# A change to a kernel

A Trainium2 kernel in Tile. Each change is traced through the code before it is run; then its result is given, and at the end why.

## The inputs

From the reference program:

~~~python
D_MODEL = 2048
BATCH = 1
SEQ = 256
DEPTH = 1
CTX_LEN = 256
GRID_W = 64
N_DIR = 2
MIX_WIDTH = D_MODEL
GLA_HEADS = 4
GLA_WIDTH = MIX_WIDTH // 2
GLA_DV = GLA_WIDTH // GLA_HEADS
GLA_DK = GLA_DV // 2
GLA_LR = 16
GLA_NORMALIZER = 16.0
MLSTM_HEADS = 4
MLSTM_WIDTH = MIX_WIDTH - GLA_WIDTH
MLSTM_DV = MLSTM_WIDTH // MLSTM_HEADS
MLSTM_DK = MLSTM_DV // 2
CHUNK = 64
D_FF = 128 * ((8 * D_MODEL // 3 + 127) // 128)
CONV_K = 3
EPS = 1e-6
PROJ_SIZES = (GLA_HEADS * GLA_DK, GLA_HEADS * GLA_DK, GLA_WIDTH, GLA_WIDTH, GLA_LR,
              MLSTM_HEADS * MLSTM_DK, MLSTM_HEADS * MLSTM_DK, MLSTM_WIDTH, MLSTM_WIDTH,
              N_DIR * 2 * MLSTM_HEADS)
PROJ_WIDTH = sum(PROJ_SIZES)
PROJ_SPLITS = tuple(int(s) for s in np.cumsum(PROJ_SIZES)[:-1])
DEPTH_2 = 2
PLE_DIM = 256
POOL_EXPAND = 2
E_POOL = POOL_EXPAND * D_MODEL
POOL_WINDOWS = (2, 4, 8, 16)
N_POOL_GROUPS = len(POOL_WINDOWS)
G_POOL = E_POOL // N_POOL_GROUPS
N_HEADS = D_MODEL // 128
V_DIM = 128
def setup_inputs(seed=0):
    out = dict(first_inputs(seed))
    for name, value in second_inputs(seed + 1).items():
        if name != "x":
            out[name + "_2"] = value
    return out
def setup_inputs(seed=0):
    import zlib
    import numpy as np
    out = dict(_drawn_inputs(seed))
    spreads = {}
    factors = {'mlstm_g_norm': 3.092,
     'conv_b': 8.0,
     'post_norm_2': 2.855,
     'pool_scale_2': 3.519,
     'mla_q_norm_2': 6.518,
     'mla_kv_norm_2': 4.033,
     'ple_norm_2': 23.098}
    for name, (base, spread) in spreads.items():
        noise = np.random.default_rng([zlib.crc32(name.encode()), seed]).standard_normal(out[name].shape)
        drawn = base * np.exp(spread * noise) if base else spread * noise
        out[name] = __import__('jax').numpy.asarray(drawn.astype(out[name].dtype))
    for name, factor in factors.items():
        out[name] = (out[name] * factor).astype(out[name].dtype)
    return out
~~~

## The kernel

This version passes the check below. Parts that the changes do not touch are left out, as marked.

~~~python
import contextlib
import numpy as np
import concourse.bass as bass
import concourse.mybir as mybir
F32 = mybir.dt.float32
F32R = mybir.dt.float32r
I32 = mybir.dt.int32
AF = mybir.ActivationFunctionType
ALU = mybir.AluOpType
AX = mybir.AxisListType
PSUM = bass.MemoryType.PSUM
P = 128
D = 2048
T = 256
EPS = 1e-6
DFF = 5504
NFC = DFF // P
EPOOL = 4096
WINDOWS = (2, 4, 8, 16)
BIG = 1e30
OUTG = ((0, 512), (512, 512), (1024, 512), (1536, 256), (1792, 256))
NG = len(OUTG)
MODS = {"inputs": 1.0, "keys": 1.0, "values": 1.25, "gates": 0.75, "output": 0.5, "ffn": 0.15}
SIDE = {"keys": 1.0, "queries": 1.0, "values": 1.4, "gates": 1.6, "attention": 1.3}
AHEAD = 1000
URGENT = 1500
_CONST_COLS = {}
# ... lines 28 to 32 left out
    def put(name, a):
        nonlocal col
        a = np.asarray(a, np.float32)
        _CONST_COLS[name] = (col, col + a.shape[1])
        parts.append(a)
        col += a.shape[1]
# ... lines 39 to 52 left out
def _level_masks():
    i = np.arange(P)[:, None]
    j = np.arange(P)[None, :]
    m = [(i // (2 * s) == j // (2 * s)) & (i // s != j // s) for s in (1 << n for n in range(7))]
    return np.ascontiguousarray(np.concatenate(m, axis=1), dtype=np.float32)
CONSTS = _consts()
MASKS = _level_masks()
NCONST = CONSTS.shape[1]
class Stream:
    def __init__(self):
        self.gen, self.rate, self.due = None, 0.0, 0.0
    def set(self, gen, rate):
        self.drain()
        self.gen, self.rate, self.due = gen, rate, 0.0
    def step(self):
        if self.gen is not None and next(self.gen, None) is None:
            self.gen = None
        return self.gen is not None
    def tick(self):
        self.due += self.rate
        while self.due >= 1:
            self.due -= 1
            self.step()
    def drain(self):
        while self.step():
            pass
class Kern:
    def __init__(self, tc, a, dbg=None, stop=99):
        self.tc, self.nc, self.a = tc, tc.nc, a
        self.dbg = dbg or {}
        self.stop = stop
        self.uid = 0
        self.mods, self.side = Stream(), Stream()
        self.nacc, self.five = 0, False
    def nm(self, s="t"):
        self.uid += 1
        return f"{s}_{self.uid}"
    def b8(self, shape=(P, 2048), dt=F32):
        return self.pool.tile(list(shape), dt, tag="b8", bufs=14, name=self.nm("b8"))
    def t4(self, shape=(P, 1024), dt=F32):
        return self.pool.tile(list(shape), dt, tag="t4", bufs=4, name=self.nm("t4"))
    def t2(self, shape=(P, 512), dt=F32):
        return self.pool.tile(list(shape), dt, tag="t2", bufs=6, name=self.nm("t2"))
    def t1(self, shape=(P, 256), dt=F32):
        return self.pool.tile(list(shape), dt, tag="t1", bufs=6, name=self.nm("t1"))
    def sm(self, shape, dt=F32):
        return self.pool.tile(list(shape), dt, tag="sm", bufs=28, name=self.nm("sm"))
    def one(self, shape, tag):
        return self.pool.tile(list(shape), F32, tag=tag, bufs=1, name=self.nm(tag))
    def keep(self, shape, name, dt=F32):
        return self.pool.tile(list(shape), dt, tag=name, bufs=1, name=name)
    def acc(self):
        self.nacc += 1
        if self.five and self.nacc % 5 == 0:
            return self.psm()
        return self.psum.tile([P, 512], F32, tag="acc", bufs=4, name=self.nm("acc"))
    def ps(self):
        return self.psum.tile([P, 512], F32, tag="ps", bufs=3, name=self.nm("ps"))
    def psm(self):
        return self.psum.tile([P, 512], F32, tag="mod", bufs=1, name=self.nm("mod"))
    def tap(self, name, ap):
        if name in self.dbg:
            self.nc.sync.dma_start(self.dbg[name], ap.bitcast(F32) if ap.dtype == F32R else ap)
    def c(self, name):
        lo, hi = _CONST_COLS[name]
        return self.cst[:, lo:hi]
    def urgent(self, yes=True):
        return self.tc.high_priority(URGENT) if yes else contextlib.nullcontext()
    def load_raw(self, ap3, nk, ncol):
        raw = self.pool.tile([P, 1024], F32, tag="raw", bufs=4, name=self.nm("raw"))
        rv = raw[:, : nk * ncol].rearrange("p (k n) -> p k n", k=nk)
        self.nc.sync.dma_start(rv, ap3)
        return raw, rv
    def load_w(self, ap3, nk, ncol):
        n = nk * ncol
        raw, _ = self.load_raw(ap3, nk, ncol)
        wh, wl = self.split_w(raw, n)
        return (wh[:, :n].rearrange("p (k n) -> p k n", k=nk),
                wl[:, :n].rearrange("p (k n) -> p k n", k=nk))
    def split_w(self, raw, n):
        nc = self.nc
        wh = self.pool.tile([P, 1024], F32R, tag="wh", bufs=4, name=self.nm("wh"))
        wl = self.pool.tile([P, 1024], F32R, tag="wl", bufs=4, name=self.nm("wl"))
        with self.tc.high_priority(AHEAD):
            nc.scalar.copy(wh[:, :n], raw[:, :n])
            nc.vector.tensor_tensor(out=wl[:, :n], in0=raw[:, :n], in1=wh[:, :n].bitcast(F32), op=ALU.subtract)
        return wh, wl
    def units(self, w, c0, ncol, kts, nk=None):
        nk = nk or max(1, 1024 // ncol)
        kts = list(kts)
        for i in range(0, len(kts), nk):
            ks = kts[i:i + nk]
            self.tick()
            src = w[ks[0] * P:(ks[-1] + 1) * P, c0:c0 + ncol].rearrange("(k p) n -> p k n", p=P)
            wh, wl = self.load_w(src, len(ks), ncol)
            yield ks, wh, wl
    def tick(self):
        self.mods.tick()
        self.side.tick()
    def mm3(self, out, lh, ll, rh, rl, first, last):
        mm = self.nc.tensor.matmul
        mm(out, lh, rh, start=first, stop=False)
        mm(out, lh, rl, start=False, stop=False)
        mm(out, ll, rh, start=False, stop=last)
    def a_form(self, accs, xs, units, k_first, k_last, ncol=512, woff=0):
        for ks, wh, wl in units:
            for acc, (xh, xl) in zip(accs, xs):
                for i, kt in enumerate(ks):
                    self.mm3(acc, xh(kt), xl(kt), wh[:, i, woff:woff + ncol], wl[:, i, woff:woff + ncol],
                             kt == k_first, kt == k_last)
    def b_form(self, accs, xh, xl, units, k_first, k_last, offs=None):
        offs = offs or [i * P for i in range(len(accs))]
        for ks, wh, wl in units:
            for acc, o in zip(accs, offs):
                for i, kt in enumerate(ks):
                    self.mm3(acc, wh[:, i, o:o + P], wl[:, i, o:o + P], xh(kt), xl(kt),
                             kt == k_first, kt == k_last)
    def b2_form(self, accs, f, units, k_first, k_last):
        mm = self.nc.tensor.matmul
        for ks, wh, wl in units:
            for j, acc in enumerate(accs):
                o = slice(j * P, (j + 1) * P)
                for i, kt in enumerate(ks):
                    mm(acc, wh[:, i, o], f.both(kt), start=kt == k_first, stop=False)
                    mm(acc[:, :T], wl[:, i, o], f(kt)[0], start=False, stop=kt == k_last)
    def b2_group(self, w, c0, hx, n=4, kts=range(16)):
        accs = [self.acc() for _ in range(n)]
        kts = list(kts)
        self.b2_form(accs, hx, self.units(w, c0, n * P, kts), kts[0], kts[-1])
        return accs
    def join(self, out, acc):
        t = self.t1()
        self.nc.scalar.copy(t, acc[:, T:])
        self.nc.vector.tensor_tensor(out=out, in0=acc[:, :T], in1=t, op=ALU.add)
    def rstd(self, ss, n, cols=1, keep=None):
        nc = self.nc
        ms = self.sm([P, cols]) if keep is None else keep[:, :cols]
        nc.vector.tensor_scalar(out=ms, in0=ss, scalar1=1.0 / n, scalar2=EPS, op0=ALU.mult, op1=ALU.add)
        r = self.sm([P, cols])
        nc.gpsimd.tensor_tensor(out=r, in0=ms, in1=self.mhalf[:, :cols], op=ALU.pow)
        return r
    def sumsq(self, src, n, out):
        junk = self.junk
        for o in range(0, n, 512):
            w = min(512, n - o)
            self.nc.scalar.activation(out=junk[:, :w], in_=src[:, o:o + w], func=AF.Square,
                                      accum_out=out[:, o // 512:o // 512 + 1])
    def row_rstd(self, src, n=D):
        nc = self.nc
        k = n // 512
        part = self.sm([P, 4])
        self.sumsq(src, n, part)
        if k > 1:
            ss = self.sm([P, 1])
            nc.vector.tensor_reduce(out=ss, in_=part[:, :k], axis=AX.X, op=ALU.add)
        else:
            ss = part[:, :1]
        return self.rstd(ss, n)
    def bcast_row(self, ap1d, n=D):
        t = self.b8()[:, :n]
        self.nc.sync.dma_start(t, ap1d.partition_broadcast(P))
        return t
    def store_split(self, src, h, l):
        nc = self.nc
        nc.scalar.copy(h, src)
        nc.vector.tensor_tensor(out=l, in0=src, in1=h.bitcast(F32), op=ALU.subtract)
    def xposed(self, srcs, kts, dst, scale=None, shift=None, rs=None):
        nc = self.nc
        nt = len(srcs)
        for k0 in range(0, len(kts), 2):
            pair = kts[k0:k0 + 2]
            pt = self.ps()
            pv = pt.rearrange("p (k t) -> p k t", k=2)
            for i, kt in enumerate(pair):
                for t in range(nt):
                    nc.tensor.transpose(pv[:, i, t * P:(t + 1) * P], srcs[t](kt), self.ident)
            for i, kt in enumerate(pair):
                h, l = dst(kt)
                v = pv[:, i, :nt * P]
                if shift is not None:
                    tmp = self.t1()[:, :nt * P]
                    if kt % 2:
                        nc.scalar.activation(out=tmp, in_=v, func=AF.Identity, scale=scale(kt), bias=shift(kt))
                    else:
                        nc.vector.tensor_scalar(out=tmp, in0=v, scalar1=scale(kt), scalar2=shift(kt),
                                                op0=ALU.mult, op1=ALU.add)
                    self.store_split(tmp, h, l)
                elif scale is not None:
                    nc.scalar.activation(out=h, in_=v, func=AF.Copy, scale=scale(kt))
                    nc.vector.scalar_tensor_tensor(out=l, in0=v, scalar=scale(kt), in1=h.bitcast(F32),
                                                   op0=ALU.mult, op1=ALU.subtract)
                else:
                    nc.scalar.copy(h, v)
                    nc.vector.tensor_tensor(out=l, in0=v, in1=h.bitcast(F32), op=ALU.subtract)
    def act_pair(self, nkt, dt=F32R):
        ts = [self.b8((P, 4, 2, T), dt) for _ in range((nkt + 3) // 4)]
        def f(kt):
            t = ts[kt // 4]
            return t[:, kt % 4, 0, :], t[:, kt % 4, 1, :]
        f.both = lambda kt: ts[kt // 4][:, kt % 4].rearrange("p x t -> p (x t)")
        return f
    @staticmethod
    def b_ops(f):
        return (lambda kt: f(kt)[0]), (lambda kt: f(kt)[1])
    @staticmethod
    def a_ops(f, tt):
        s = slice(tt * P, (tt + 1) * P)
        return (lambda kt: f(kt)[0][:, s]), (lambda kt: f(kt)[1][:, s])
    def run(self):
        tc, nc = self.tc, self.nc
        with tc.tile_pool(name="main", bufs=1) as self.pool, \
                tc.tile_pool(name="psum", bufs=1, space=PSUM) as self.psum, \
                tc.tile_pool(name="dram", bufs=1, space=bass.MemoryType.DRAM) as self.dram:
            with self.tc.manual_schedule(engines={mybir.EngineType.SP}):
                self.setup()
                self.mix_in()
# ... lines 269 to 283 left out
    def rows_T(self, srcs, dst, col):
        nc = self.nc
        t = self.t1((P, P))
        r = 0
        for ap in srcs:
            n = ap.shape[0]
            nc.scalar.dma_start(t[r:r + n, :], ap)
            r += n
        pt = self.ps()
        nc.tensor.transpose(pt[:, :r], t[:r, :], self.ident[:r, :r])
        nc.vector.tensor_copy(dst[:, col:col + r], pt[:, :r])
    def setup(self):
        nc, a = self.nc, self.a
        cr = self.t1((P, P))
        with self.urgent():
            nc.sync.dma_start(cr[0:16, :], a["c"].rearrange("b (k p) -> (b k) p", p=P))
            nc.scalar.dma_start(cr[16:32, :], a["c_ctx"].rearrange("(k p) -> k p", p=P))
# ... lines 301 to 309 left out
        self.pp = [self.dram.tile([2, P, D], F32, name=f"pp{i}") for i in range(2)]
        self.ple = self.ple_steps()
        nc.scalar.activation(out=cr[0:32, :], in_=cr[0:32, :], func=AF.Silu)
        self.cs = self.keep([P, 64], "cs")
        nc.vector.memset(self.cs, 0.0)
        pt = self.ps()
        nc.tensor.transpose(pt[:, :32], cr[0:32, :], self.ident[:32, :32])
        cv = self.cs[:, 0:32].rearrange("p (k r) -> p k r", r=2)
        nc.vector.tensor_copy(cv[:, :, 0], pt[:, 0:16])
        nc.vector.tensor_copy(cv[:, :, 1], pt[:, 16:32])
# ... lines 320 to 330 left out
    def rows(ap):
        return ap.rearrange("(k p) -> k p", p=P)
    def tokens(self, i, src):
        for half in range(2):
            self.xt[i + half] = self.b8((P, 2, 1024))
            self.nc.sync.dma_start(self.xt[i + half], src[0, :, half * 1024:(half + 1) * 1024].rearrange(
                "(t p) n -> p t n", p=P))
    def setup_later(self):
        nc, a = self.nc, self.a
        rows = self.rows
        self.lev = self.keep([P, 7 * P], "lev", mybir.dt.uint8)
        t = self.t4()
        nc.scalar.dma_start(t[:, :7 * P], a["masks"])
        nc.vector.tensor_copy(self.lev, t[:, :7 * P])
        self.vec2 = self.keep([P, 104], "vec2")
        self.rows_T([rows(a["pool_scale_2"][0]), a["ple_norm_2"].rearrange("l (k p) -> (l k) p", p=P),
                     rows(a["mla_q_norm_2"][0]), rows(a["mla_kv_norm_2"][0]),
                     a["pre_norm_2"].rearrange("l (k p) -> (l k) p", p=P)], self.vec2, 0)
        self.pscale = self.vec2[:, 0:32]
        self.plen = (self.vec2[:, 32:48], self.vec2[:, 48:64])
        self.qn = self.vec2[:, 64:68]
        self.kvn = self.vec2[:, 68:72]
        self.pre = (self.vec2[:, 72:88], self.vec2[:, 88:104])
        self.convw = self.keep([P, 10 * NFC], "convw")
        cw = a["conv_w"][0].rearrange("a b (k p) -> (a b k) p", p=P)
        for r0 in range(0, 9 * NFC, P):
            r1 = min(9 * NFC, r0 + P)
            last = [rows(a["conv_b"][0])] if r1 == 9 * NFC else []
            self.rows_T([cw[r0:r1, :]] + last, self.convw, r0)
        self.convb = self.convw[:, 9 * NFC:]
    def mod_pe(self, c0, n, secs):
        nc, a = self.nc, self.a
        m = n * len(secs)
        pt = self.psm()[:, :m]
        for k0 in range(0, 16, 4):
            wm = self.b8((P, 4, m))
            for i, sec in enumerate(secs):
                src = a["w_mod"][0, k0 * P:(k0 + 4) * P, sec * D + c0:sec * D + c0 + n]
                nc.sync.dma_start(wm[:, :, i * n:(i + 1) * n], src.rearrange("(k p) n -> p k n", p=P))
            ins = None
            for j in range(4):
                k = k0 + j
                with self.tc.issue_after(ins) if ins is not None else contextlib.nullcontext():
                    ins = nc.tensor.matmul(pt[32 * j:32 * j + 32, :], self.cs[:, 2 * k:2 * k + 32], wm[:, j, :],
                                           start=k < 4, stop=k >= 12, tile_position=(0, 32 * j)).ins
            if k0 < 12:
                yield 1
        ev = self.t2()[:, :m]
        nc.scalar.copy(ev, pt)
        for q in range(m // P):
            nc.tensor.transpose(pt[:, q * P:(q + 1) * P], ev[:, q * P:(q + 1) * P], self.ident)
        pv = self.sm([P, 8])[:, :2 * m // P].rearrange("p (k r) -> p k r", r=2)
        nc.vector.tensor_reduce(out=pv, in_=pt.rearrange("p (q j r) -> p q r j", j=4, r=32)[:, :, 0:2, :], axis=AX.X,
                                op=ALU.add)
        nk = n // P
        s = slice(c0 // P, c0 // P + nk)
        wide = lambda v: v[:, s].unsqueeze(2).broadcast_to([P, nk, 2])
        for i, sec in enumerate(secs):
            dst = self.mod[sec][:, s, :]
            nc.vector.tensor_tensor(out=dst, in0=pv[:, i * nk:(i + 1) * nk], in1=wide(self.bm[sec]), op=ALU.add)
            if sec in (1, 4):
                nc.vector.tensor_tensor(out=dst, in0=dst, in1=wide(self.g1 if sec == 1 else self.g2), op=ALU.mult)
        yield 1
    def mod_vec(self, sec, blk):
        nc, a = self.nc, self.a
        c0 = sec * D + blk * 512
        ev = self.one([P, 512], "ev")
        for k0 in range(0, 16, 2):
            src = a["w_mod"][0, k0 * P:(k0 + 2) * P, c0:c0 + 512].rearrange("(k p) n -> p k n", p=P)
            _, rv = self.load_raw(src, 2, 512)
            for i in range(2):
                cc = self.cs[:, 2 * (k0 + i):2 * (k0 + i) + 1]
                if k0 + i == 0:
                    nc.vector.tensor_scalar(out=ev, in0=rv[:, i, :], scalar1=cc, scalar2=None, op0=ALU.mult)
                else:
                    nc.vector.scalar_tensor_tensor(out=ev, in0=rv[:, i, :], scalar=cc, in1=ev,
                                                   op0=ALU.mult, op1=ALU.add)
            if k0 < 14:
                yield 1
        if sec == 2:
            pt = self.ps()
            nc.tensor.matmul(pt[0:1], self.c("one"), ev, start=True, stop=True)
            b, g = self.t2(), self.t2()
# ... lines 414 to 418 left out
        if sec == 5:
            pt = self.ps()
            nc.tensor.matmul(pt, self.c("one").broadcast_to([P, P]), ev, start=True, stop=True)
            if blk % 2 == 0:
                self.gtr.append(self.t4())
            b = self.t2()
            nc.sync.dma_start(b, a["b_mod"][0, c0:c0 + 512].partition_broadcast(P))
            nc.vector.tensor_tensor(out=self.gtr[-1][:, (blk % 2) * 512:(blk % 2 + 1) * 512], in0=pt, in1=b, op=ALU.add)
            yield 1
            return
        pv = self.ps()[:, :8].rearrange("p (k r) -> p k r", r=2)
        for q in range(4):
            nc.tensor.matmul(pv[:, q, :], ev[:, q * P:(q + 1) * P], self.c("one").broadcast_to([P, 2]),
# ... lines 432 to 434 left out
        dst = self.mod[sec][:, s, :]
# ... lines 436 to 439 left out
    def mod_steps(self):
        self.gtr = []
        self.gtd = self.dram.tile([1, D], F32, name="gtd")
        for b in range(16):
            yield from self.mod_vec(2 + b // 4, b % 4)
            self.mods_done = b + 1
    def mix_in(self):
        nc, a = self.nc, self.a
        w = a["w_in"][0]
        def normalise(i):
            part = self.sm([P, 2, 4])
            with self.urgent():
                for tt in range(2):
                    for q in range(4):
                        v = self.xt[i + q // 2][:, tt, q % 2 * 512:(q % 2 + 1) * 512]
                        if tt:
                            nc.vector.scalar_tensor_tensor(out=self.junk2, in0=v, scalar=1.0, in1=v, op0=ALU.mult,
                                                           op1=ALU.mult, accum_out=part[:, tt, q:q + 1])
                        else:
                            self.square_sum(v, part[:, tt, q:q + 1])
                ss = self.sm([P, 2])
                nc.vector.tensor_reduce(out=ss, in_=part, axis=AX.X, op=ALU.add)
                r = self.rstd(ss, D, 2)
                for half, tt in ((0, 0), (0, 1), (1, 0), (1, 1)):
                    t = self.xt[i + half][:, tt, :]
                    nc.vector.tensor_scalar(out=t, in0=t, scalar1=r[:, tt:tt + 1], scalar2=None, op0=ALU.mult)
        normalise(2)
        hc = self.act_pair(16)
        hl = self.act_pair(16)
        self.hl = hl
        forms = [self.a_ops(hc, 0), self.a_ops(hc, 1), self.a_ops(hl, 0), self.a_ops(hl, 1)]
        gates = self.t2((112, 2, T))
        gk_acc = [self.acc() for _ in range(4)]
        gvc = self.b8((P, 2, 1024))
        self.gv = self.b8((P, 2, 1024))
        blocks = [(k, k + 2) for k in range(0, 16, 2)]
        nb = len(blocks)
        def mod_block(b):
            lo, hi = blocks[b]
            return self.mod_pe(lo * P, (hi - lo) * P, (0, 1))
        def hidden(b, ti):
            kts = list(range(*blocks[b]))
            x, dst = (self.xt[2:4], hl) if ti == 0 else (self.xt[0:2], hc)
            self.xposed([(lambda kt, tt=tt: x[kt // 8][:, tt, kt % 8 * P:(kt % 8 + 1) * P]) for tt in range(2)], kts, dst,
                        scale=lambda kt: self.a1[:, kt, ti:ti + 1], shift=lambda kt: self.s1[:, kt, ti:ti + 1])
        def pieces(b):
            kts = list(range(*blocks[b]))
            def add(dst, acc):
                if b == 0:
                    nc.vector.tensor_copy(dst, acc)
                else:
                    nc.vector.tensor_tensor(out=dst, in0=acc, in1=dst, op=ALU.add)
            order = (2, 3, 0, 1)
            for tt in order:
                self.a_form([gk_acc[tt]], [forms[tt]], ws[b, 0], 0, 15)
                yield 1
            for half in range(2):
                for tt in order:
                    acc = self.ps()
                    self.a_form([acc], [forms[tt]], ws[b, 1 + half], kts[0], kts[-1])
                    add((gvc if tt < 2 else self.gv)[:, tt % 2, half * 512:(half + 1) * 512], acc)
                    yield 1
            acc = self.ps().rearrange("p (i t) -> p i t", i=2)[:112]
            for i, hx in enumerate((hc, hl)):
                for kt in kts:
                    for part in range(2):
                        nc.tensor.matmul(acc[:, i, :], wg[kt // 8][:, kt % 8, :], hx(kt)[part],
                                         start=kt == kts[0] and part == 0, stop=kt == kts[-1] and part == 1)
            add(gates, acc)
            yield 1
        ws = {}
        def weights(b, i):
            if b < nb:
                ws[b, i] = list(self.units(w, 512 + 512 * i, 512, range(*blocks[b])))
        for _ in mod_block(0):
            pass
        hidden(0, 0)
        weights(0, 0)
        self.tokens(0, a["ctx"])
        normalise(0)
        hidden(0, 1)
        weights(0, 1)
        wg = self.gate_weights(w)
        weights(0, 2)
        for b in range(nb):
            mods = mod_block(b + 1) if b + 1 < nb else iter(())
            if b == nb // 2:
                self.setup_later()
                self.mods_done = 0
                self.mods.set(self.mod_steps(), MODS["inputs"])
            weights(b + 1, 0)
            for i, _ in enumerate(pieces(b)):
                if i == 4:
                    weights(b + 1, 1)
                if i == 8:
                    weights(b + 1, 2)
                if i % 2 == 0:
                    next(mods, None)
                if i == 8 and b + 1 < nb:
                    hidden(b + 1, 0)
                if i == 10 and b + 1 < nb:
                    hidden(b + 1, 1)
        self.tap("hl", hl(0)[0])
        self.gkq = self.b8((P, 2, 4, T))
        self.queries = False
        def k_evac(accs, dst, scale):
            kc = []
            for tt in range(4):
                t = self.t2()
                nc.scalar.activation(out=t, in_=accs[tt], func=AF.Copy, scale=scale)
                if tt < 2:
                    kc.append(t)
                    continue
                pt = self.ps()
                for h in range(4):
                    nc.tensor.transpose(pt[:, h * P:(h + 1) * P], t[:, h * P:(h + 1) * P], self.ident)
                nc.vector.tensor_copy(dst[:, :, (tt - 2) * P:(tt - 1) * P], pt.rearrange("p (h t) -> p h t", h=4))
            return kc
        gkc = k_evac(gk_acc, self.gkq[:, 0], 1.0)
        self.gates(gates)
        self.tc.keep_in_program_order(nc.scalar.preload_act_table_set("natural_log_exp_and_others"))
        self.mods.rate = MODS["keys"]
        self.side.set(self.gla_context(gkc, gvc), SIDE["keys"])
        self.mk = self.t4((P, 4, T))
        accs = [self.acc() for _ in range(4)]
        self.a_form(accs, forms, self.units(w, 3600, 512, range(16)), 0, 15)
        self.mkc = k_evac(accs, self.mk, float(P) ** -0.5)
        self.side.set(self.gla_scores(), SIDE["queries"])
        accs = self.b_group(w, 0, hl)
        for h in range(4):
            nc.scalar.activation(out=self.gkq[:, 1, h, :], in_=accs[h], func=AF.Copy, scale=float(P) ** -0.5)
        self.queries = True
        self.mods.rate = MODS["values"]
        self.side.rate = SIDE["values"]
        self.mvd = self.dram.tile([4, P, 1024], F32, name="mvd")
        for g in range(2):
            accs = [self.acc() for _ in range(4)]
            self.a_form(accs, forms, self.units(w, 4112 + 512 * g, 512, range(16)), 0, 15)
            for tt in range(4):
                t = self.t2()
                nc.scalar.copy(t, accs[tt])
                nc.scalar.dma_start(self.mvd[tt, :, g * 512:(g + 1) * 512], t)
        self.side.drain()
    def log_sigmoid(self, xs, ts):
        nc = self.nc
        for t in ts:
            nc.scalar.activation(out=t, in_=t, func=AF.Exp, scale=-1.0)
        for t in ts:
            nc.scalar.activation(out=t, in_=t, func=AF.Ln, bias=1.0)
        for x, t in zip(xs, ts):
            nc.vector.scalar_tensor_tensor(out=x, in0=x, scalar=0.0, in1=t, op0=ALU.min, op1=ALU.subtract)
    def gate_weights(self, w):
        nc, a = self.nc, self.a
        raw = self.t2((P, 16, 32))
        nc.sync.dma_start(raw[:, :, 0:16], w[:, 3072:3088].rearrange("(k p) n -> p k n", p=P))
        nc.sync.dma_start(raw[:, :, 16:32], w[:, 6160:6176].rearrange("(k p) n -> p k n", p=P))
        pad = self.t4((P, 16, 48))
        nc.gpsimd.memset(pad, 0.0)
        nc.vector.tensor_copy(pad[:, :, 0:16], raw[:, :, 0:16])
        gv = raw[:, :, 16:32].rearrange("p k (d t h) -> p k d t h", d=2, t=2)
        for d in range(2):
            for ty in range(2):
                c = 32 + 8 * ty + 4 * d
                nc.vector.tensor_copy(pad[:, :, c:c + 4], gv[:, :, d, ty, :])
        wg = [self.t4((P, 8, 112), F32R) for _ in range(2)]
        for i, t in enumerate(wg):
            src = pad[:, i * 8:i * 8 + 8]
            self.store_split(src, t[:, :, 0:48], t[:, :, 64:112])
            nc.scalar.copy(t[:, :, 48:64], src[:, :, 16:32])
        return wg
    def gates(self, gates):
# ... lines 611 to 630 left out
        nc.vector.tensor_scalar(out=self.logi, in0=g[32:40], scalar1=bg[:, 0:1], scalar2=None, op0=ALU.add)
        pt = self.ps()
        nc.tensor.matmul(pt[0:8], self.ident[32:48, 40:48], g[32:48], start=True, stop=True)
        nc.vector.tensor_scalar(out=self.logf, in0=pt[0:8], scalar1=bg[:, 1:2], scalar2=None, op0=ALU.add)
    def gla_context(self, gkc, gvc):
        nc = self.nc
        Kc, la = self.b8((P, 2, 2, 512)), self.b8((P, 2, 2, 512))
        for d in range(2):
            for tt in range(2):
                pt = self.ps()
                nc.tensor.matmul(pt, self.glr[:, tt * P:(tt + 1) * P], self.wlr[:, d, :], start=True, stop=True)
                nc.scalar.activation(out=Kc[:, d, tt, :], in_=pt, func=AF.Abs)
                nc.scalar.copy(la[:, d, tt, :], pt)
            yield 1
        t = self.t2((8, 512))
        nc.scalar.activation(out=t, in_=self.logf, func=AF.Abs)
        flat = lambda v: v.rearrange("p a b n -> p (a b n)")
        self.log_sigmoid((flat(la), self.logf), (flat(Kc), t))
        yield 1
        for d in range(2):
            tri = self.t1((P, P))
            nc.vector.tensor_scalar(out=tri, in0=self.c("mf" if d == 0 else "mr"), scalar1=1.0, scalar2=None,
                                    op0=ALU.min)
            for tt in range(2):
                other = (d == 0 and tt == 0) or (d == 1 and tt == 1)
                pt = self.ps()
                nc.tensor.matmul(pt, tri, la[:, d, tt, :], start=True, stop=not other)
                if other:
                    nc.tensor.matmul(pt, self.c("one").broadcast_to([P, P]), la[:, d, 1 - tt, :], start=False, stop=True)
                nc.scalar.activation(out=Kc[:, d, tt, :], in_=pt, func=AF.Exp, scale=1.0 / 16)
                nc.vector.tensor_tensor(out=Kc[:, d, tt, :], in0=Kc[:, d, tt, :], in1=gkc[tt], op=ALU.mult)
            yield 1
        self.S = self.b8((P, 2, 4, T))
        for d in range(2):
            for hp in range(2):
                pt = self.ps().rearrange("p (h v) -> p h v", h=2)
                for hh in range(2):
                    h = hp * 2 + hh
                    for tt in range(2):
                        nc.tensor.matmul(pt[:, hh, :], Kc[:, d, tt, h * P:(h + 1) * P],
                                         gvc[:, tt, h * T:(h + 1) * T], start=tt == 0, stop=tt == 1)
                nc.scalar.copy(self.S[:, d, hp * 2:hp * 2 + 2, :], pt)
                yield 1
    def dir_scan(self, out, f, tmp):
        nc = self.nc
        one = self.ones_row
        nc.vector.tensor_tensor_scan(out=out, data0=one, data1=f, initial=0.0, op0=ALU.mult, op1=ALU.add)
        nc.vector.tensor_tensor_scan(out=tmp[:, ::-1], data0=one, data1=f[:, ::-1], initial=0.0,
                                     op0=ALU.mult, op1=ALU.add)
        self.merge_dir(out, tmp)
    def merge_dir(self, out, tmp):
        nc = self.nc
        nc.vector.tensor_scalar(out=tmp, in0=tmp, scalar1=self.c("dirr")[0:8], scalar2=None, op0=ALU.mult)
        nc.vector.scalar_tensor_tensor(out=out, in0=out, scalar=self.c("dirf")[0:8], in1=tmp,
                                       op0=ALU.mult, op1=ALU.add)
    def row8(self):
        return self.t1((8, T))
    def ml_state(self):
        nc = self.nc
        mkc = self.mkc
        mvc = self.b8((P, 2, 4, 257))
        self.mv = self.b8((P, 2, 4, 257))
        for dst, t0 in ((mvc, 0), (self.mv, 2)):
# ... lines 694 to 700 left out
        G = self.one([8, 1], "G")
# ... lines 702 to 708 left out
        nc.scalar.activation(out=g, in_=g, func=AF.Exp)
        pt = self.ps()
        for tt in range(2):
            nc.tensor.transpose(pt[:, tt * 8:tt * 8 + 8], g[:, tt * P:(tt + 1) * P], self.ident[:8, :8])
# ... lines 713 to 716 left out
        for h in range(4):
            for d in range(2):
                pc = self.ps()
                for tt in range(2):
                    vs = self.t2((P, 257))
                    r = tt * 8 + d * 4 + h
                    nc.vector.tensor_scalar(out=vs, in0=mvc[:, tt, h, :], scalar1=wc[:, r:r + 1], scalar2=None,
                                            op0=ALU.mult)
                    nc.tensor.matmul(pc[:, :257], mkc[tt][:, h * P:(h + 1) * P], vs, start=tt == 0, stop=tt == 1)
                nc.scalar.copy(self.C[:, d, h, :], pc[:, :257])
                yield 1
    def b_group(self, w, c0, hx, n=4, kts=range(16)):
        accs = [self.acc()[:, :T] for _ in range(n)]
        kts = list(kts)
        xh, xl = self.b_ops(hx)
        self.b_form(accs, xh, xl, self.units(w, c0, n * P, kts), kts[0], kts[-1])
        return accs
    def a_group(self, w, c0, hx, kts, ncol=512):
        accs = [self.acc()[:, :ncol] for _ in range(2)]
        kts = list(kts)
        self.a_form(accs, [self.a_ops(hx, 0), self.a_ops(hx, 1)], self.units(w, c0, ncol, kts), kts[0], kts[-1],
                    ncol=ncol)
        return accs
    def gate_group(self, w, c0, func, y):
        nc = self.nc
        for g in range(2):
            accs = self.a_group(w, c0 + 512 * g, self.hl, range(16))
            for tt in range(2):
                o = y[:, tt, g * 512:(g + 1) * 512]
                t = self.t2()
                nc.scalar.activation(out=t, in_=accs[tt], func=func)
                nc.vector.tensor_tensor(out=o, in0=o, in1=t, op=ALU.mult)
# ... lines 749 to 759 left out
        def steps():
            yield from self.gla_out(self.scT, self.Qd)
            yield from self.ml_state()
            self.ml_prep()
            yield 1
            yield from self.ml_out()
        self.side.set(steps(), SIDE["gates"])
        accs = self.b_group(w, 3088, self.hl)
# ... lines 768 to 773 left out
    def gla_scores(self):
# ... lines 775 to 781 left out
        for d in range(2):
            for hp in range(2):
                pt = self.ps()
                for hh in range(2):
                    h = hp * 2 + hh
# ... lines 787 to 795 left out
        for d in range(2):
# ... lines 797 to 801 left out
            yield 1
        while not self.queries:
            yield 1
        for it in range(2):
            s = slice(it * P, (it + 1) * P)
            pt = self.ps().rearrange("p (h t) -> p h t", h=4)
            for h in range(4):
                nc.tensor.matmul(pt[:, h, :], gk[:, h, s], gq[:, h, s], start=True, stop=True)
# ... lines 810 to 813 left out
        for n in range(8):
            s = 1 << n
            nb = 1024 // (2 * s)
            kq = self.b8((P, 2, 4, T))
            v = lambda t: t.rearrange("p (b x s) -> p b x s", x=2, s=s)
# ... lines 819 to 850 left out
    def head_norm(self, o, cols):
        nc = self.nc
        part = self.sm([P, 4])
        for i, x in enumerate(o):
            nc.scalar.activation(out=self.junk[:, :T], in_=x, func=AF.Square, accum_out=part[:, i:i + 1])
        return self.rstd(part, T, 4)
# ... lines 857 to 878 left out
    def ml_prep(self):
# ... lines 880 to 885 left out
        G = self.G
# ... lines 887 to 892 left out
        pt = self.ps()
        for tt in range(2):
# ... lines 895 to 902 left out
    def ml_out(self):
        nc = self.nc
        mk, mq = self.mk, self.mq
# ... lines 906 to 908 left out
        def weigh(h, d):
# ... lines 910 to 921 left out
            E = self.t2((P, 384))
# ... lines 923 to 957 left out
        def norm(h):
            part = self.sm([P, 2])
            for jt in range(2):
                x = self.yml[:, jt, h * T:(h + 1) * T]
                nc.scalar.activation(out=self.junk[:, :T], in_=x, func=AF.Square, accum_out=part[:, jt:jt + 1])
            rr = self.rstd(part, T, 2)
            for jt in range(2):
                x = self.yml[:, jt, h * T:(h + 1) * T]
                nc.vector.scalar_tensor_tensor(out=x, in0=x, scalar=rr[:, jt:jt + 1], in1=self.mnorm, op0=ALU.mult,
                                               op1=ALU.mult)
# ... lines 968 to 979 left out
    def mix_out(self):
# ... lines 981 to 984 left out
        for tt in range(2):
# ... lines 986 to 989 left out
        def src(tt):
            def f(kt):
                y = self.ygla if kt < 8 else self.yml
                return y[:, tt, (kt % 8) * P:(kt % 8 + 1) * P]
            return f
        self.xposed([src(0), src(1)], list(range(16)), yT)
        sums = self.sums(1)
        for g, (c0, n) in enumerate(OUTG):
# ... lines 998 to 1009 left out
        self.x1 = self.dram.tile([2, P, D], F32, name="x1")
        for tt in range(2):
# ... lines 1012 to 1021 left out
    def sums(self, kinds):
        return self.pool.tile([P, kinds, 2, NG], F32, tag="sums", bufs=2, name=self.nm("sums"))
    def total(self, sums, kinds):
        tot = self.sm([P, kinds, 2])
        self.nc.vector.tensor_reduce(out=tot, in_=sums, axis=AX.X, op=ALU.add)
        return tot
    def square_sum(self, src, out):
        n = src.shape[-1]
        self.nc.scalar.activation(out=self.junk[:, :n], in_=src, func=AF.Square, accum_out=out)
    def norm_T(self, xs, rs, scale, shift=None):
        nc = self.nc
        dst = self.act_pair(16)
# ... lines 1034 to 1072 left out
        def down(p):
            lo, hi = cuts[p]
            for c0 in range(0, D, 512):
                accs = self.a_group(wd[lo * P:hi * P, :], c0, prods[p], range(hi - lo))
                for tt in range(2):
                    o = dn[tt][:, c0:c0 + 512]
                    if p == 0:
                        nc.scalar.copy(o, accs[tt])
                    else:
                        nc.vector.tensor_tensor(out=o, in0=accs[tt], in1=o, op=ALU.add)
# ... lines 1083 to 1107 left out
        for tt in range(2):
# ... lines 1109 to 1121 left out
        for tt in range(2):
# ... lines 1123 to 1125 left out
    def row_scale(self, r):
        nc = self.nc
        dg = self.t1()
        for tt in range(2):
            nc.vector.tensor_scalar(out=dg[:, tt * P:(tt + 1) * P], in0=self.ident, scalar1=r[:, tt:tt + 1],
                                    scalar2=None, op0=ALU.mult)
        pt = self.ps()[:, :T]
        nc.tensor.matmul(pt, self.c("one").broadcast_to([P, P]), dg, start=True, stop=True)
        self.rcol = r
        self.rrow = self.one([P, 512], "ev")[:, :T]
        nc.scalar.copy(self.rrow, pt)
    def turn_block(self, dst, b, scale):
        self.xposed([(lambda kt, t=t: t[:, kt * P:(kt + 1) * P]) for t in self.x], [2 * b, 2 * b + 1], dst, scale=scale)
    def turn(self, dst, g, scale):
        c0, n = OUTG[g]
        with self.urgent(g == NG - 1):
            for b in range(c0 // 256, (c0 + n) // 256):
                self.turn_block(dst, b, scale)
# ... lines 1144 to 1168 left out
        for g, (c0, n) in enumerate(OUTG):
# ... lines 1170 to 1184 left out
            def update(b):
                s = slice(b * 256, (b + 1) * 256)
                for tt in range(2):
                    x = self.x[tt][:, s]
                    nc.vector.scalar_tensor_tensor(out=x, in0=outs[tt][:, s], scalar=r[:, tt:tt + 1], in1=x,
                                                   op0=ALU.mult, op1=ALU.add)
# ... lines 1191 to 1220 left out
    def ple_fill(self, n):
        for _ in range(n):
            next(self.ple)
# ... lines 1224 to 1229 left out
        for tt in range(2):
            nc.sync.dma_start(pp[tt], self.pp[layer][tt])
        for g, (c0, n) in enumerate(OUTG):
# ... lines 1233 to 1252 left out
    def pool_layer(self):
# ... lines 1254 to 1256 left out
        def u_part(j):
            f = self.act_pair(8)
            for half in range(2):
                accs = self.b2_group(wi, j * 1024 + half * 512, xn)
                self.window(accs, j, lambda i: f(half * 4 + i))
            return f
        def g_part(j):
            t = self.b8((P, 8, T))
            for half in range(2):
                accs = self.b2_group(wi, EPOOL + j * 1024 + half * 512, xn)
                for i in range(4):
                    o = t[:, half * 4 + i, :]
                    self.join(o, accs[i])
                    nc.vector.tensor_tensor(out=o, in0=o, in1=self.rrow, op=ALU.mult)
                    nc.scalar.activation(out=o, in_=o, func=AF.Silu)
            return t
# ... lines 1273 to 1287 left out
        for j in range(4):
# ... lines 1289 to 1291 left out
            if j == 0:
                xd = self.dram.tile([2, P, D], F32, name="xd")
# ... lines 1294 to 1296 left out
        for tt in range(2):
# ... lines 1298 to 1302 left out
    def window(self, accs, j, dst):
        nc = self.nc
        w = WINDOWS[j]
        PAD = 16
        mk = lambda: self.t4((P, 4, PAD + T))
# ... lines 1308 to 1338 left out
        for tt in range(2):
# ... lines 1340 to 1362 left out
    def rope(self, dst, src, tt, n):
        nc = self.nc
        c = self.cos[:, tt, :].unsqueeze(1).broadcast_to([P, n, 32])
        s = self.sin[:, tt, :].unsqueeze(1).broadcast_to([P, n, 32])
        x1, x2 = src[:, :, 0:32], src[:, :, 32:64]
        for o, xa, xb, op in ((dst[:, :, 0:32], x1, x2, ALU.subtract), (dst[:, :, 32:64], x2, x1, ALU.add)):
            t = self.t1((P, n, 32))
            nc.vector.tensor_tensor(out=t, in0=xb, in1=s, op=ALU.mult)
            nc.vector.tensor_tensor(out=o, in0=xa, in1=c, op=ALU.mult)
            nc.vector.tensor_tensor(out=o, in0=o, in1=t, op=op)
    def mla_layer(self):
# ... lines 1374 to 1376 left out
        xd = self.dram.tile([2, P, D], F32, name="xd1")
        for tt in range(2):
# ... lines 1379 to 1381 left out
        for c0, n in ((0, 364), (364, 364), (728, 360)):
# ... lines 1383 to 1386 left out
        for c0, gn in ((0, self.qn), (512, self.kvn)):
# ... lines 1388 to 1399 left out
        pt = self.ps()
        for tt in range(2):
# ... lines 1402 to 1410 left out
        def head_units(w, h0, nh, c0, nc_):
            per = 1024 // (nh * nc_)
            for k0 in range(0, 4, per):
                self.tick()
                raw = self.pool.tile([P, 1024], F32, tag="raw", bufs=4, name=self.nm("raw"))
                rv = raw.rearrange("p (k h c) -> p k h c", k=per, c=nc_)
                for i in range(per):
                    nc.sync.dma_start(rv[:, i], w[k0 + i, :, h0:h0 + nh, c0:c0 + nc_])
                wh, wl = self.split_w(raw, 1024)
                yield (list(range(k0, k0 + per)), wh.rearrange("p (k n) -> p k n", k=per),
                       wl.rearrange("p (k n) -> p k n", k=per))
        def head_b(w, qd, c0, f, dst):
            accs = [self.acc()[:, :T] for _ in range(4)]
            xh, xl = self.b_ops(f)
            self.b_form(accs, xh, xl, head_units(w, qd * 4, 4, c0, P), 0, 3)
            for h in range(4):
                nc.scalar.copy(dst[:, h, :], accs[h])
        def head_a(w, h0, nh, c0, n, f):
            accs = [self.acc() for _ in range(2)]
            self.a_form(accs, [self.a_ops(f, 0), self.a_ops(f, 1)], head_units(w, h0, nh, c0, n), 0, 3)
            return accs
# ... lines 1432 to 1436 left out
        def split(h):
            if yl[h // 8] is None:
                yh[h // 8], yl[h // 8] = [self.b8((P, 8, T), F32R) for _ in range(2)]
            self.store_split(head(ys, h), head(yh, h), head(yl, h))
# ... lines 1441 to 1512 left out
        def turned(es):
            ptr = self.ps()
            for tt in range(2):
                for kt in range(tt + 1):
                    o = (tt + kt) * P
                    nc.tensor.transpose(ptr[:, o:o + P], es[tt][:, kt * P:(kt + 1) * P], self.ident)
            pT = self.t2((P, 384))
            nc.scalar.copy(pT, ptr[:, :384])
            return pT
# ... lines 1522 to 1561 left out
        for tt in range(2):
# ... lines 1563 to 1565 left out
_INS = ["x", "c", "ctx", "c_ctx", "w_mod", "b_mod", "g_norm1", "g_norm2", "w_in", "gla_w_lr", "gla_b_lr",
# ... lines 1567 to 1570 left out
def kernel(**inputs):
# ... lines 1572 to 1578 left out
    for name in _INS + ["consts", "masks"]:
        arr = np.ascontiguousarray(data[name])
        arrays[f"in_{name}_dram"] = arr
        args[name] = nc.dram_tensor(f"in_{name}_dram", arr.shape, _mybir.dt.from_np(arr.dtype),
                                    kind="ExternalInput").ap()
    args["out"] = nc.dram_tensor("out_0_dram", (1, T, D), F32, kind="ExternalOutput").ap()
# ... lines 1585 to 1589 left out
~~~

## The check

Each version is built for the chip and then run in the instruction-level simulator with its race detector on. The run must end, and the outputs must be finite and agree with the reference within bounds. A version can fail by a data race, a semaphore race, a deadlock, NaN or inf, wrong values, a read of memory that it has not written, or a refusal by the build. The simulator fills memory that was never written with NaN and refuses most reads of bytes that still belong to an earlier tile. Tile gives a tile its slot at its first write; tiles of one tag take their slots in the order in which the code first writes them, while other ready work may be reordered; a deadlock over slots is found when the kernel is built. The race detector takes semaphore waits and drains, with what follows from them, as order. Queue order serves between TensorE's matmuls and transposes, except in the row-tile case below; on another engine it does not order a compute instruction's write after an earlier compute instruction's read, whatever the distance. It also counts as data races, when nothing orders them, two engines on one PSUM bank and 32-partition quadrant, reads included; two matmuls from different row tiles of one tiling mode into one bank and quadrant; and two Pool instructions in which different Q7 cores both read or both write the same 16 partitions, the cores being counted from each operand's start partition. A wait on an engine's compute instruction covers its earlier compute instructions. Most reads of SBUF or PSUM bytes last written under another tensor's name are refused, padding included.

## Change 1, to the kernel above

~~~diff
--- before.py
+++ after.py
@@ -358,21 +358,29 @@
             last = [rows(a["conv_b"][0])] if r1 == 9 * NFC else []
             self.rows_T([cw[r0:r1, :]] + last, self.convw, r0)
         self.convb = self.convw[:, 9 * NFC:]
-    def mod_pe(self, c0, n, secs):
+    def mod_pe(self, c0, n, secs, pairs):
         nc, a = self.nc, self.a
         m = n * len(secs)
         pt = self.psm()[:, :m]
+        wms = []
         for k0 in range(0, 16, 4):
             wm = self.b8((P, 4, m))
             for i, sec in enumerate(secs):
                 src = a["w_mod"][0, k0 * P:(k0 + 4) * P, sec * D + c0:sec * D + c0 + n]
                 nc.sync.dma_start(wm[:, :, i * n:(i + 1) * n], src.rearrange("(k p) n -> p k n", p=P))
+            wms.append(wm)
+            if pairs and len(wms) == 1:
+                yield 1
+                continue
             ins = None
-            for j in range(4):
-                k = k0 + j
-                with self.tc.issue_after(ins) if ins is not None else contextlib.nullcontext():
-                    ins = nc.tensor.matmul(pt[32 * j:32 * j + 32, :], self.cs[:, 2 * k:2 * k + 32], wm[:, j, :],
-                                           start=k < 4, stop=k >= 12, tile_position=(0, 32 * j)).ins
+            for wm, k1 in ((wms[-1], k0), (wms[0], k0 - 4))[:len(wms)]:
+                for j in range(4):
+                    k = k1 + j
+                    with self.tc.issue_after(ins) if ins is not None else contextlib.nullcontext():
+                        ins = nc.tensor.matmul(pt[32 * j:32 * j + 32, :], self.cs[:, 2 * k:2 * k + 32], wm[:, j, :],
+                                               start=k0 < 8 and k1 == k0 if pairs else k0 == 0,
+                                               stop=k0 == 12 and (k1 < k0 or not pairs), tile_position=(0, 32 * j)).ins
+            wms = []
             if k0 < 12:
                 yield 1
         ev = self.t2()[:, :m]
@@ -470,13 +478,15 @@
         forms = [self.a_ops(hc, 0), self.a_ops(hc, 1), self.a_ops(hl, 0), self.a_ops(hl, 1)]
         gates = self.t2((112, 2, T))
         gk_acc = [self.acc() for _ in range(4)]
+        early = 2
+        mk0 = self.b8((P, 4, 512))
         gvc = self.b8((P, 2, 1024))
         self.gv = self.b8((P, 2, 1024))
         blocks = [(k, k + 2) for k in range(0, 16, 2)]
         nb = len(blocks)
         def mod_block(b):
             lo, hi = blocks[b]
-            return self.mod_pe(lo * P, (hi - lo) * P, (0, 1))
+            return self.mod_pe(lo * P, (hi - lo) * P, (0, 1), 1 < b < nb - 1)
         def hidden(b, ti):
             kts = list(range(*blocks[b]))
             x, dst = (self.xt[2:4], hl) if ti == 0 else (self.xt[0:2], hc)
@@ -499,6 +509,12 @@
                     self.a_form([acc], [forms[tt]], ws[b, 1 + half], kts[0], kts[-1])
                     add((gvc if tt < 2 else self.gv)[:, tt % 2, half * 512:(half + 1) * 512], acc)
                     yield 1
+            if b < early:
+                for tt in order:
+                    acc = self.ps()
+                    self.a_form([acc], [forms[tt]], ws[b, 3], kts[0], kts[-1])
+                    add(mk0[:, tt, :], acc)
+                    yield 1
             acc = self.ps().rearrange("p (i t) -> p i t", i=2)[:112]
             for i, hx in enumerate((hc, hl)):
                 for kt in kts:
@@ -510,7 +526,7 @@
         ws = {}
         def weights(b, i):
             if b < nb:
-                ws[b, i] = list(self.units(w, 512 + 512 * i, 512, range(*blocks[b])))
+                ws[b, i] = list(self.units(w, 512 + 512 * i if i < 3 else 3600, 512, range(*blocks[b])))
         for _ in mod_block(0):
             pass
         hidden(0, 0)
@@ -521,6 +537,7 @@
         weights(0, 1)
         wg = self.gate_weights(w)
         weights(0, 2)
+        weights(0, 3)
         for b in range(nb):
             mods = mod_block(b + 1) if b + 1 < nb else iter(())
             if b == nb // 2:
@@ -533,6 +550,8 @@
                     weights(b + 1, 1)
                 if i == 8:
                     weights(b + 1, 2)
+                    if b + 1 < early:
+                        weights(b + 1, 3)
                 if i % 2 == 0:
                     next(mods, None)
                 if i == 8 and b + 1 < nb:
@@ -542,11 +561,15 @@
         self.tap("hl", hl(0)[0])
         self.gkq = self.b8((P, 2, 4, T))
         self.queries = False
-        def k_evac(accs, dst, scale):
+        def k_evac(accs, dst, scale, part=None):
             kc = []
             for tt in range(4):
                 t = self.t2()
-                nc.scalar.activation(out=t, in_=accs[tt], func=AF.Copy, scale=scale)
+                if part is None:
+                    nc.scalar.activation(out=t, in_=accs[tt], func=AF.Copy, scale=scale)
+                else:
+                    nc.vector.tensor_tensor(out=t, in0=accs[tt], in1=part[:, tt, :], op=ALU.add)
+                    nc.scalar.mul(t, t, scale)
                 if tt < 2:
                     kc.append(t)
                     continue
@@ -562,8 +585,8 @@
         self.side.set(self.gla_context(gkc, gvc), SIDE["keys"])
         self.mk = self.t4((P, 4, T))
         accs = [self.acc() for _ in range(4)]
-        self.a_form(accs, forms, self.units(w, 3600, 512, range(16)), 0, 15)
-        self.mkc = k_evac(accs, self.mk, float(P) ** -0.5)
+        self.a_form(accs, forms, self.units(w, 3600, 512, range(2 * early, 16)), 2 * early, 15)
+        self.mkc = k_evac(accs, self.mk, float(P) ** -0.5, mk0)
         self.side.set(self.gla_scores(), SIDE["queries"])
         accs = self.b_group(w, 0, hl)
         for h in range(4):
~~~

### Trace

1. Hunks in order.
- `mod_pe`: new argument `pairs`; with it, two `wm` tiles (tag b8) are loaded before their matmuls; new `start`/`stop` flags on `pt` (tag mod, one bank).
- `mix_in`: `early = 2`, new `mk0`, tag b8, (128, 4, 512) fp32, 8 KiB per partition.
- `mod_block`: `pairs` true for b = 2..6.
- `pieces`: for b = 0, 1, four more groups on tag ps, reading `ws[b, 3]`, adding into `mk0`.
- `weights`: i = 3 loads columns 3600..4111 (tags raw, wh, wl).
- `weights(0, 3)` before the loop, `weights(1, 3)` at i == 8 of b = 0.
- `k_evac`: optional `part` added on VectorE, then `nc.scalar.mul`.
- The mLSTM key projection runs kt 4..15 and adds `mk0`.

2. Flags in `mod_pe` without pairs. `wms` holds one tile, `[:1]` keeps `(wms[-1], k0)`. `start` parses as `(k0 < 8 and k1 == k0) if pairs else k0 == 0`, so it is `k0 == 0`, and `stop` is `k0 == 12`. These equal the old `k < 4` and `k >= 12`.

3. Flags with pairs. k0=0: load, yield, continue. k0=4: `wms[-1]` with k1=4 (k 4..7, start true), then `wms[0]` with k1=0 (k 0..3, start false). k0=8: `wms` was reset, so load and yield. k0=12: k 12..15, then k 8..11 with stop true. Each tile meets its own k range. Does a start clear another group's bits? The Trainium skill, PSUM — Partial Sum Buffer, states that the first-matmul flag clears the bank only over the quadrants written. Each j owns partitions 32j..32j+31 and has one start, on its first matmul. Yields fall at k0 = 0, 4, 8 and at the end, four as before. The sums are the same 16 terms.

4. Weight slots: the order of first writes. Each `weights(b, i)` covers two kt with `nk = 1024 // 512 = 2`, so it is one unit: one `raw`, one `wh`, one `wl`, each tag with `bufs=4`. `list(...)` traces the load and split at the call. Yields per block for b < 2: i 0..3 read ws[b,0], 4..7 read ws[b,1], 8..11 read ws[b,2], 12..15 read ws[b,3], 16 is the gates.
The write order of tag wh is A(0,0), B(0,1), C(0,2), D(0,3), E(1,0) at the loop top, F(1,1) at i=4, G(1,2) and H(1,3) at i=8, then (2,0) at the top of b=1.
E is the fifth tile, so it takes a slot only when one of A to D is released; here that is A, whose readers, pieces 0..3, come first. F needs B released (pieces 4..7), G needs C (8..11), H needs D (12..15). In the old code the writes of F and G each came after the readers of the tile four back had been traced. Now each write is traced before those readers.

5. Does a write traced ahead of its releasing readers close a cycle? It does if those readers depend on the waiting tile through data, through another tag's write order, or through a fixed queue. The wh and wl writes are `nc.scalar.copy(wh...)` and `nc.vector.tensor_tensor(out=wl...)`, on engines where other ready work may be reordered. Pieces 0..3 of b=0 read A, `hl`, `hc` and write `gk_acc` (tag acc, 4 slots); none reads E. The queue under `manual_schedule(engines={mybir.EngineType.SP})` is taken here as program order, which is the stricter reading; SP issues the `raw` loads and `wm` loads.

6. SP and tag raw, b=0. raw tiles are released once split. rawE takes rawA's slot, and A's split needs no wait. rawF, rawG, rawH take the slots of rawB, rawC, rawD, all split freely into the four wh slots. So SP does not stall on raw in b=0, and the `wm` loads of `mod_block(1)` at i = 0, 2, 4, 6 go out.

7. SP and tag raw, b=1. raw(2,0) needs rawE split, so A released: pieces(0) 0..3, which need nothing later on SP. raw(2,1) at i=4 needs rawF split, so pieces(0) 4..7. raw(2,2) at i=8 needs rawG split, so pieces(0) 8..11. raw(3,0) needs H split, so pieces(0) 12..15. All these readers lie in the earlier block and take only loads issued earlier. For wh: (2,0) waits for E's readers, pieces(1) 0..3; (2,1) for F, (2,2) for G, (3,0) for H, (3,1) for (2,0). From (3,1) onward, three units per block, the releasing readers are traced before the write again. raw(3,1) needs (2,0) split, that is pieces(1) 0..3, which need `hidden(1, *)` from `mod_block(1)`, already issued. No SP cycle appears.

8. Tag ps (3 slots), written in code order. In b=0: pieces 4..8, `hidden(1,0)` transposes at i=8, pieces 9, 10, `hidden(1,1)`, 11..15, gates. `hidden` reads `a1`/`s1` from `mod_block(1)`, finished at i=6, and writes t1 and `hl` or `hc`. Each ps tile is freed by an evacuation that needs no wh tile. Pieces 12..15 need a slot for `mk0`, which leads to tag b8.

9. Tag b8 (14 slots). Long-lived tiles in the printed lines: `xt` 4, `hc` 4, `hl` 4, `gvc`, `self.gv`, which makes 14 before any `wm`. That count leaves no room for the `wm` tiles of the passing code, so slots at first write must resolve it. `act_pair` tile n is first written at block 2n; `xt[0]` and `xt[2]` die after block 3. While `mod_block(b+1)` loads during block b: b=0, 1: 4 xt + 2 + gvc + gv = 8, plus `mk0` 9. `mod_block(3)`, `mod_block(4)`: hc/hl 4, total 11, plus a pair 13. After `hidden(3,*)` two xt go: 9 less nothing further, i.e. 2 + 4 + 3 = 9; `hidden(4)` gives 11; pairs of blocks 5, 6 give 13. `hidden(6)` adds two: 2 + 8 + 3 = 13; `mod_block(7)` has `pairs` false and needs one `wm`: 14, each freed by its own four matmuls. `mod_block(4)` runs in b=3 before `hidden(4)` and needs at most 13. The upper end of the bound `1 < b < nb - 1` fits the count exactly.

10. Tag b8 after the loop. `hidden(7,*)` frees the last two xt: 8 + 3 = 11. `gkq` 12, `Kc`, `la` 14. `self.S` needs a fifteenth unless one is freed. `la` is last read by the `tri` and `self.c("one")` matmuls, before S is written, so S takes its slot. Those steps depend on ps and t1, t2, not on S. `mk0` is freed at `k_evac`. Printed `mod_vec` uses no b8. The left-out parts of setup, gates, mod_vec and gla_scores are not visible; the count rests on printed lines. With 12 kt there are 6 units instead of 8, so the side stream ticks 6 times; the remainder runs at `self.side.set`, which drains.

11. Tag t2 (6 slots) with the later drain. `gkc` (2) is last read at side step 5, within six ticks; the four S steps, one ticked, read `Kc` and `gvc`. `k_evac` holds `mkc` (2) and transients as before.

12. Values of `mk0`. `add` copies at b == 0 and adds at b == 1, for all four tt, kt 0..3, with start at `kts[0]`. The rest starts at kt 4 and stops at 15. `k_evac` forms (acc + part) × scale. The `tensor_tensor` has one PSUM input, which is legal, and `nc.scalar.mul(t, t, scale)` is ordered by the framework's waits. No tag grows, so space is unchanged.

13. Weighing. Flags, coverage and values close. The riskiest new access is the split of `ws[1, 0]`, the fifth wh tile, traced before its slot frees; it closes because `self.a_form([gk_acc[tt]], [forms[tt]], ws[b, 0], 0, 15)` depends on nothing behind it. The b8 count reaches 14 without exceeding it. A slot deadlock is the remaining possibility, through b8 tiles in left-out lines; the forecast is a pass.

Verdict before the run: it passes the check (chance of passing: 66 in 100).

### Result

The version passed the check. It also gave the right result on a Trainium2 chip.

## Why change 1 passed

A near version deadlocked:

~~~text
DeadlockException: Deadlock detected!
Tile b8_283_1523 (needed by I-1524, InstDMACopy from kernel.py::370) is waiting for a slot of tag 'b8' of pool 'main' (bufs=14); all of that tag's slots are held by b8_11_120, b8_12_121, b8_13_122, b8_14_123, b8_15_124, b8_16_125, b8_17_126, b8_18_127, b8_24_133, b8_25_134, b8_26_135, b8_282_1508, b8_3_72, b8_41_197.
If the tiles on a line above must be live at the same time, raise bufs= for their tag or give some of them another tag.
  line 1608, in kernel: with _tile.TileContext(nc, schedule_with_timeline_sim=True) as tc:
~~~

From that version to this one:

~~~diff
--- before.py
+++ after.py
@@ -487,5 +487,5 @@
         def mod_block(b):
             lo, hi = blocks[b]
-            return self.mod_pe(lo * P, (hi - lo) * P, (0, 1), b > 1)
+            return self.mod_pe(lo * P, (hi - lo) * P, (0, 1), 1 < b < nb - 1)
         def hidden(b, ti):
             kts = list(range(*blocks[b]))
~~~

The tightest place is tag `b8` with `bufs=14`: the change adds the long-lived `mk0`, and with `pairs` two `wm` tiles must be live together, because the newer tile's matmuls are traced first: `((wms[-1], k0), (wms[0], k0 - 4))`.

`mod_block(7)` runs during block 6. Live then are four `hc`, four `hl`, two `xt`, `mk0`, `gvc` and `self.gv`: 13. One slot is left. The bound `1 < b < nb - 1` turns pairs off there, so each `wm` is freed by its own four matmuls before the next loads. For `mod_block(2..6)` the count is at most 11 plus a pair, 13.

The near version has `b > 1`. Its message lists 14 holders: eight consecutive (`b8_11_120` to `b8_18_127`, likely `hc`, `hl`), three consecutive (`b8_24_133` to `b8_26_135`, likely `mk0`, `gvc`, `self.gv`), `b8_3_72` and `b8_41_197` (likely the `xt` halves), and `b8_282_1508`, likely the first `wm`. `b8_283_1523`, likely the second, needs a fifteenth slot. The first frees only after matmuls queued behind the second's, and the `xt` halves wait for `hidden(7, *)`, which needs this modulation.

The deciding rule, at most `bufs` live tiles per tag, comes from the code and the message. The kernel before the change had no `mk0` and no pairs: 12 plus one `wm`.

The trace in hindsight. Step 9 decided it: 2 + 8 + 3 = 13, one `wm` makes 14; the near version's 14 holders match.

Step 4 is false in "Now each write is traced before those readers": that holds for E and H. F at i == 4 and G at i == 8 are traced after the first reader (pieces 4 and 8) of B and C, before the other three.

Step 9 is also wrong in giving `mod_block(4)` a total of 11. It runs in block 3, after `hidden(3, *)` was traced in block 2, so two `xt` are gone: 2 + 4 + 3 = 9, and its pair makes 11. The bound of at most 13 still holds.

Step 5 took SP as program order by assumption. Steps 9 and 10 rested on left-out parts of `setup`, `gates`, `mod_vec` and `gla_scores`. The pass shows that neither hid a deadlock, and nor did the early split of `ws[1, 0]`, which step 13 ranked above `b8` as the riskiest access.

To carry over. When a change adds a long-lived tile to a tag or holds two of its tiles until a common reader, count the tag's live tiles by first write and last read at every loop trip, the last included, against `bufs`.
